# A change to a kernel

A Trainium2 kernel in raw Bass. Each change is traced through the code before it is run; then its result is given, and at the end why.

## The inputs

From the reference program:

~~~python
D_MODEL = 1024
BATCH = 1
SEQ = 512
DEPTH = 1
DEC_BATCH = 8
DEC_SEQ = 16
PAST_LEN = 512
CHUNK = 64
N_MEM = 256
EPS = 1e-6
GDN_HEADS = 4
GDN_DK = 128
GDN_DV = 128
GDN_CONV = 4
GDN_QK = GDN_HEADS * GDN_DK
GDN_V = GDN_HEADS * GDN_DV
GDN_CONV_DIM = 2 * GDN_QK + GDN_V
SC_DIM = 256
SC_GROUPS = 4
SC_CONV = 3
SB_HEADS = 4
SB_DH = 64
SB_W = SB_HEADS * SB_DH
SB_BLOCK = 128
D_MIX = GDN_V + SC_DIM + SB_W
IN_SIZES = (GDN_QK, GDN_QK, GDN_V, GDN_V, GDN_HEADS, GDN_HEADS,
            SC_DIM, SC_DIM, SC_DIM, SB_W, SB_W, SB_W)
D_IN = 2 * GDN_QK + 2 * GDN_V + 2 * GDN_HEADS + 3 * SC_DIM + 3 * SB_W
MEM_HEADS = 4
MEM_DH = 128
MEM_W = MEM_HEADS * MEM_DH
D_FF = 2816
FFN_CONV = 3
kernel_name = "hybrid_streaming_encoder_step"
F32 = jnp.float32
~~~

The reference program's inputs, by name, type and shape:

~~~text
x_prompt: float32 [1, 512, 1024]
x_sample: float32 [8, 16, 1024]
mem_prompt: float32 [1, 256, 1024]
state_gdn: float32 [1, 8, 4, 128, 128]
cache_gdn_conv: float32 [1, 8, 3, 1536]
cache_sc_conv: float32 [1, 8, 2, 256]
cache_sb_k: float32 [1, 8, 512, 4, 64]
cache_sb_v: float32 [1, 8, 512, 4, 64]
cache_mem_k: float32 [1, 8, 256, 4, 128]
cache_mem_v: float32 [1, 8, 256, 4, 128]
cache_ffn_conv: float32 [1, 8, 2, 2816]
norm_mix_g: float32 [1, 1024]
w_in: float32 [1, 1024, 3592]
gdn_conv_w: float32 [1, 4, 1536]
gdn_A_log: float32 [1, 4]
gdn_dt_bias: float32 [1, 4]
gdn_norm_g: float32 [1, 128]
sc_conv_w: float32 [1, 3, 256]
sc_norm_g: float32 [1, 256]
sb_norm_g: float32 [1, 256]
w_mix_out: float32 [1, 1024, 1024]
norm_mem_g: float32 [1, 1024]
mem_in_norm_g: float32 [1, 1024]
w_mq: float32 [1, 1024, 512]
w_mk: float32 [1, 1024, 512]
w_mv: float32 [1, 1024, 512]
mq_norm_g: float32 [1, 128]
mk_norm_g: float32 [1, 128]
w_mo: float32 [1, 512, 1024]
norm_ffn_g: float32 [1, 1024]
w_gate: float32 [1, 1024, 2816]
w_up: float32 [1, 1024, 2816]
ffn_conv_w: float32 [1, 3, 2816]
w_down: float32 [1, 2816, 1024]
~~~

## The kernel

This version passes the check below. Parts that the changes do not touch are left out, as marked.

~~~python
# ... lines 1 to 6 stand in the diff
ACT = mybir.ActivationFunctionType
AX = mybir.AxisListType
P = 128
D_MODEL, SEQ, DEC_BATCH, DEC_SEQ, PAST_LEN = 1024, 512, 8, 16, 512
KD = D_MODEL // P
TOK = SEQ + DEC_BATCH * DEC_SEQ
PT = SEQ // P
NT = TOK // P
HALF = TOK // 2
N_MEM, EPS = 256, 1e-6
HEADS, DK = 4, 128
GDN_DIM = 3 * HEADS * DK
SC_DIM, SB_W, SB_DH = 256, 256, 64
D_IN = 3592
D_FF = 2816
FT = D_FF // P
GAB = 2048
# ... lines 24 to 29 stand in the diff
BLOCK = 64
LM_RING = 10
X_PARTS = 4
SAMPLE_LEVELS = 4
LANE_SIZES = (("w8", 64), ("cacheT", 288), ("cacheS", 32), ("gmk", 128), ("gcw", 48), ("scw", 6), ("gout", 8), ("gmq", 1),
              ("dtb", 4), ("alog", 4))
# ... lines 36 to 41 left out
EARLY = 1152
# ... lines 43 to 48 left out
CQ = R3 + 16 * TOK * 4
KT = CQ + 2 * TOK * 4
YB = KT + 2 * TOK * 4
TILE = 2048
# ... lines 53 to 55 left out
def hybrid_step(nc, A, O):
    ctx = ExitStack()
    with ctx:
        at_r5 = [R5]
        def at(name, shape, offset, dt=F32):
            return nc.alloc_sbuf_tensor_at(name, shape, dt, offset=offset)
        def keep(name, shape, dt=F32):
            n = 4
            for s in shape[1:]:
                n *= s
            t = at(name, shape, at_r5[0], dt)
            at_r5[0] += (n + 31) // 32 * 32
            return t
        def sem(name):
            return ctx.enter_context(nc.semaphore(name))
        def spread(ap, axis, shape):
            return ap.unsqueeze(axis).to_broadcast(shape)
# ... lines 73 to 76 left out
        scr = [at(f"scr{n}", [P, HEADS, P], R0 + 2048 * n) for n in range(10)]
# ... lines 78 to 98 left out
        mkraw = [at(f"mkraw{n}", [P, 2, 512], R1 + 12288 + 4096 * n if n < 7 else EARLY) for n in range(DEC_BATCH)]
        kmT = [at(f"kmT{n}", [P, HEADS, N_MEM], EARLY + 4096 * n if n < 3 else R5 + 3328 + 4096 * (n - 3) if n < 5
# ... lines 101 to 103 left out
        smp_vn, smp_o = [at(f"smp{n}", [P, HEADS, P], R1 + TILE * (4 + n)) for n in range(2)]
        rsrc = [[at(f"rsrc{n}{m}", [P, HEADS, P], CQ + TILE * (2 * n + m)) for m in range(2)] for n in range(2)]
        sqG = [at(f"sqG{n}", [P, TOK], CQ + TOK * 4 * n) for n in range(2)]
# ... lines 107 to 114 stand in the diff
        wraw = [at(f"wraw{n}", [P, BLK], R2 + BLK * 4 * n) for n in range(3)]
        wlo = [at(f"wlo{n}", [P, BLK], R2 + BLK * 4 * n, F32R) for n in range(3)]
        whi_gate = at("whi_gate", [P, BLK], EARLY + 4096, F32R)
        whi = [at(f"whi{n}", [P, BLK], R2 + BLK * 4 * (3 + n), F32R) for n in range(2)]
        qkvz = at("qkvz", [P, 16, TOK], R3)
# ... lines 120 to 157 left out
        ident = keep("ident", [P, P])
        ones = keep("ones", [P, P])
# ... lines 160 to 167 left out
        own8 = keep("own8", [P, DEC_BATCH])
# ... lines 169 to 171 left out
        epsc = keep("epsc", [P, 1])
        nA = keep("nA", [P, HEADS])
# ... lines 174 to 178 left out
        gmk, gcw, scw = lane("gmk", DK), lane("gcw", 12, 4), lane("scw", 2, 3)
        gout, gmq, dtb, alog = lane("gout", 8), lane("gmq", 1), lane("dtb", HEADS), lane("alog", HEADS)
        stat = keep("stat", [P, 3, 40])
        gains = keep("gains", [P, 2, KD])
        mstat = keep("mstat", [P, 4, NT, HEADS])
        gba = keep("gba", [P, NT, 8])
# ... lines 185 to 191 stand in the diff
        etotS = keep("etotS", [P, HEADS, DEC_BATCH])
        cst = keep("cst", [P, 12, 27])
        scst = keep("scst", [P, 2, 18])
# ... lines 195 to 199 left out
        bank = [ctx.enter_context(nc.psum_tensor(f"bank{b}", [P, 512], F32)) for b in range(8)]
        bank_full = [sem(f"bank_full{b}") for b in range(8)]
        bank_free = [sem(f"bank_free{b}") for b in range(8)]
        w_loaded = [sem(f"w_loaded{n}") for n in range(3)]
# ... lines 204 to 211 stand in the diff
            "max_ready", "prob_ready", *[f"mc_loaded{n}" for n in range(DEC_BATCH)],
            *[f"mv_loaded{n}" for n in range(DEC_BATCH)], "om_hi", "qz_ready", "ffn_conv", "ffn_silu", "ahi_ready",
            "alo_ready", "out_sb", "out_mk", "out_mv", "out_rows", "out_frows", "out_pstate", "out_sstate",
            "out_y", "dve_chain", "act_chain", "pool_chain")}
        def flat(t):
            return t[:, :, :].rearrange("p a b -> p (a b)")
# ... lines 218 to 232 left out
        def tri(i):
            return uptri if i < PT else up16
# ... lines 235 to 239 left out
        use = {}
# ... lines 241 to 245 left out
        def filled(eng, key):
            b, n = use[key]
            eng.wait_ge(bank_full[b], n)
            return b
        def evacuated(eng, key):
            b, n = use[key]
            eng.wait_ge(bank_free[b], n)
# ... lines 253 to 258 left out
        def lo_cut(eng, i):
            mine = sum(on_dve(j) == on_dve(i) for j in range(i + 1))
            eng.wait_ge(s["w_lo_dve" if on_dve(i) else "w_lo_ready"], mine)
        def passed(eng, key):
            kind, what = ends[key]
            if kind == "bank":
                filled(eng, what)
            else:
                eng.wait_ge(s["kstep"], what)
# ... lines 268 to 276 left out
        B_SC, B_SX = [cols(A["w_in"], SCOL + SC_DIM * n) for n in (1, 2)]
        B_QKV = [cols(A["w_in"], 256 * n) for n in range(6)]
        B_Z = [cols(A["w_in"], 256 * n) for n in (6, 7)]
        B_SB = cols(A["w_in"], SCOL)
# ... lines 281 to 293 left out
        NI = 20
        SB_ITEMS = [("p", h, i) for h in (0, 1) for i in range(PT)] + [("s", p, None) for p in range(4)] \
            + [("p", h, i) for h in (2, 3) for i in range(PT)]
        N_S = 2 * PT
        TILES_AT = [list(range(NT)) if l < SAMPLE_LEVELS else list(range(PT)) for l in range(LEVELS)]
        GN = (4, 5, 6, 7, 0, 1, 2, 3)
        UNITS = [(name, i, c, h) for name, i in [("sC", B_SC), ("sx", B_SX)] + [(("qkv", n), b) for n, b in enumerate(B_QKV)]
                 for c in range(2) for h in range(2)]
        EVENTS = NI + DEEP
# ... lines 303 to 308 stand in the diff
        block = ctx.enter_context(nc.Block())
        @block.tensor
        def _(pe):
            T = nc.tensor
            def take(key, long=False, at=None):
                at = "long" if long else at or ring[0]
                b = rings[at][ring_at[at] % len(rings[at])]
                ring_at[at] += 1
                turns[b] += 1
                use[key] = (b, turns[b])
                if turns[b] > 1:
                    pe.wait_ge(bank_free[b], turns[b] - 1)
                return b
            def done(ins, key):
                ins.then_inc(bank_full[use[key][0]], 1)
            def step(ins, key):
                ins.then_inc(s["kstep"], 1)
# ... lines 326 to 344 left out
            def across_half(name, i, h):
# ... lines 346 to 348 left out
                for c in range(2):
                    b = take((name, c, h))
                    for k in range(KD):
                        cs = slice(c * P, (c + 1) * P)
# ... lines 353 to 359 left out
            def unit(name, i, c, h, at="bulk"):
# ... lines 361 to 363 left out
                hs, cs = slice(h * HALF, (h + 1) * HALF), slice(c * P, (c + 1) * P)
# ... lines 365 to 373 left out
            def fill():
                unit(*next(fills), at="few")
# ... lines 376 to 401 left out
            def rows_tiles(name, half, blks, left, ts):
# ... lines 403 to 405 left out
                for i in blks:
# ... lines 407 to 409 left out
                    for b, t in zip(bs, ts):
                        tt = slice(t * P, (t + 1) * P)
# ... lines 412 to 530 left out
            pe.wait_ge(s["w8_ready"], 2)
# ... lines 532 to 539 left out
            def turn_gates():
# ... lines 541 to 543 left out
                for t in range(NT):
                    ins = T.transpose(bank[b][:, 8 * t:8 * t + 8], gT[0:8, t * P:(t + 1) * P], ident[0:8, 0:8])
                done(ins, ("gates", 2))
            def turn_keys():
                for t in range(NT):
                    evacuated(pe, ("ck", 0, t))
                for hp in range(2):
                    for g, ts in enumerate(((0, 1, 2, 3), (4,))):
                        b = take(("kT", hp, g))
# ... lines 553 to 558 stand in the diff
                unit(name, i, c, h)
# ... lines 560 to 565 stand in the diff
                    for hp in range(2):
                        for g in range(2):
# ... lines 568 to 572 left out
                    turn_values(back)
                if valued is not None:
# ... lines 575 to 622 stand in the diff
                        ins = T.matmul(packed(b)[half64(g), h, :], left[half64(g), h, :], right[half64(g), h, :],
                                       start=True, stop=True)
                return ins
            def turn_vk(i):
                tt = slice(i * P, (i + 1) * P)
                for name, f0 in (("Vt", 8), ("Kt", 4)):
                    b = take((name, i))
                    for h in range(HEADS):
                        ins = T.transpose(bank[b][:, h * P:(h + 1) * P], qkvz[:, f0 + h, tt], ident[:, :])
# ... lines 632 to 722 left out
            for i in range(PT):
                tt = slice(i * P, (i + 1) * P)
# ... lines 725 to 781 left out
            def memory_rows(name, blks, part, bs, behind=lambda kk: None):
                lo_cut(pe, blks[part])
                wh, wl = wv(whi, blks[part]), wv(wlo, blks[part])
                for kk in range(4):
                    k = 4 * part + kk
                    for t in range(2):
                        o, tt = bank[bs[t]][:, :], slice(t * P, (t + 1) * P)
# ... lines 789 to 1068 left out
        def _(pool):
            G = nc.gpsimd
            chain = [0]
            def link(ins):
                chain[0] += 1
                ins.then_inc(s["pool_chain"], 1)
                pool.wait_ge(s["pool_chain"], chain[0])
# ... lines 1076 to 1082 left out
            def cut_lo(i):
                pool.wait_ge(s["w_hi_ready"], i + 1)
                G.tensor_tensor(wv(wlo, i), wv(wraw, i), wv(whi, i).bitcast(F32), ALU.subtract)\
                    .then_inc(s["w_lo_ready"], 1)
# ... lines 1087 to 1165 left out
            for h in range(HEADS):
                if h >= 2:
                    filled(pool, ("dSs", h - 2, 1))
                G.tensor_tensor(vmask[h % 2][:, :, :], spread(smp_vn[:, h, :], 1, [P, DEC_BATCH, P]),
                                spread(own8[:, :], 2, [P, DEC_BATCH, P]), ALU.mult).then_inc(s["vm_ready"], 1)
# ... lines 1171 to 1181 left out
        def _(act_e):
# ... lines 1183 to 1185 left out
            def link(ins):
                chain[0] += 1
                ins.then_inc(s["act_chain"], 1)
                e.wait_ge(s["act_chain"], chain[0])
            def cut_hi(i):
                e.wait_ge(w_loaded[i % 3], 16 * (i // 3 + 1))
                if i == B_GU[0][0]:
                    filled(e, ("ms", PT, 1))
                elif i >= 2:
                    passed(e, i - 2)
                V(wv(whi, i), wv(wraw, i), ACT.Copy).then_inc(s["w_hi_ready"], 1)
            def rstd(col, n=1, width=D_MODEL, sem="rstd_ready"):
                link(V(stat[:, 1, col:col + n], stat[:, 0, col:col + n], ACT.Ln, bias=epsc[:, :], scale=1.0 / width))
                V(stat[:, 2, col:col + n], stat[:, 1, col:col + n], ACT.Exp, scale=-0.5).then_inc(s[sem], 1)
            def hi_part(kind, n, dst):
                for g in range(2):
                    b = filled(e, (kind, n, g))
                    V(dst[:, 4 * g:4 * g + 4], quad(b), ACT.Copy).then_inc(s["h_hi_ready"], 1)
# ... lines 1204 to 1207 left out
            V(whi[0][:, BLK // 2:BLK], wraw[0][:, BLK // 2:BLK], ACT.Copy).then_inc(s["w_hi_ready"], 1)
            e.wait_ge(s["gains_loaded"], 16)
            for p in range(X_PARTS):
                e.wait_ge(s[f"x_loaded{p}"], 16)
                for k in (2 * p, 2 * p + 1):
                    V(xhi[:, k, :], xT[:, k, :], ACT.Copy, scale=gains[:, 0, k:k + 1]).then_inc(s["xhi_ready"], 1)
                if p == 3:
                    e.wait_ge(s["sqs_ready"], 2)
                V(sqx[SQX[p]][:, :, :], xT[:, 2 * p:2 * p + 2, :], ACT.Square).then_inc(s["sqx_ready"], 1)
# ... lines 1217 to 1222 left out
            V(rx[:, :], rx[:, :], ACT.Exp, scale=-0.5).then_inc(s["rx_ready"], 1)
            for k in range(KD):
                e.wait_ge(s["hf_ready"], k + 1)
                V(hhi[:, k, :], xT[:, k, :], ACT.Copy).then_inc(s["hhi_ready"], 1)
# ... lines 1227 to 1229 left out
            V(w8hi[:, :, :], w8raw[:, :, :], ACT.Copy).then_inc(s["w8_ready"], 1)
# ... lines 1231 to 1235 left out
            def gate(ct):
                e.wait_ge(s["conv_done"], ct + 3)
                V(cb[ct % 2][:, PAD:PAD + TOK], qkvz[:, ct, :], ACT.Sigmoid).then_inc(s["sig_ready"], 1)
            def conv_half(ct, key, h):
                t = cb[ct % 2]
                b = filled(e, key)
                if h == 0:
                    V(t[:, PAD:PAD + HALF], bank[b][:, 0:HALF], ACT.Copy).then_inc(bank_free[b], 1)
                    return
                V(t[:, PAD + HALF:PAD + SEQ], bank[b][:, 0:SEQ - HALF], ACT.Copy)
                V(conv_s(t)[:, :, PAD:], bank[b][:, SEQ - HALF:HALF].rearrange("p (b t) -> p b t", b=DEC_BATCH),
                  ACT.Copy).then_inc(bank_free[b], 1)
# ... lines 1248 to 1262 stand in the diff
                w = (i + 1) * P if kind == "p" else 640
                if n >= DEEP:
# ... lines 1265 to 1267 left out
                    else:
                        passed(e, ("av", n - DEEP))
                for g, (c0, c1) in enumerate(((640 - w, 640),) if kind == "p" else ((0, 512), (512, 640))):
# ... lines 1271 to 1273 left out
                    V(att_m[n % DEEP][:, c0:c1], z, ACT.Sigmoid, scale=-scale).then_inc(bank_free[b], 1)
            def sb_turned(n):
                nb = SB_ITEMS[n][2] + 1 if SB_ITEMS[n][0] == "p" else 5
                for g in range(at_banks(n)):
                    b = filled(e, ("AT", n, g))
                    w = min(4, nb - 4 * g) * P
                    V(att_t[n % DEEP][:, 512 * g:512 * g + w], bank[b][:, 0:w], ACT.Copy).then_inc(bank_free[b], 1)
            def to_sbuf_half(dst, key, h):
                b = filled(e, key)
                V(dst[:, h * HALF:(h + 1) * HALF], bank[b][:, 0:HALF], ACT.Copy).then_inc(bank_free[b], 1)
            def to_sbuf(dst, keys):
                for h in range(2):
                    to_sbuf_half(dst, keys[h], h)
            b = filled(e, ("rcol", 0))
            V(rcol[:, :], bank[b][:, 0:8 * NT].rearrange("p (t e) -> p t e", e=8)[:, :, 0], ACT.Copy).then_inc(bank_free[b], 1)
            evacuated(e, ("rcol", 0))
            for t in range(NT):
                b = filled(e, ("ck", 0, t))
                V(ckv[:, t, :], bank[b][:, :], ACT.Copy, scale=rcol[:, t:t + 1]).then_inc(bank_free[b], 1)
# ... lines 1293 to 1298 stand in the diff
                        b = filled(e, ("kT", hp, g))
                        V(kT[:, hp, c0:c0 + w], bank[b][:, 0:w], ACT.Copy).then_inc(bank_free[b], 1)
            def to_yc(hp):
                b = filled(e, ("oc", hp))
                V(yc[:, hp, 0:SEQ], bank[b][:, :], ACT.Copy).then_inc(bank_free[b], 1)
            def samples_to_yc():
                b = filled(e, ("oc", 2))
                for h2 in range(2):
                    r = slice(64 * h2, 64 * h2 + 64)
# ... lines 1308 to 1311 left out
            def values_out(n):
# ... lines 1313 to 1316 left out
                V(ovs[x % 2][:, :], bank[b][:, 0:P], ACT.Copy).then_inc(bank_free[b], 1)
            for u, (name, i, c, h) in enumerate(UNITS):
# ... lines 1319 to 1323 left out
                elif name != "sx":
                    if h == 0 and ct < 2:
                        e.wait_ge(s["conv_done"], ct + 1)
                    elif h == 0:
                        e.wait_ge(s["silu_done"], ct - 1)
# ... lines 1329 to 1331 left out
                if u in EVENT_AT:
# ... lines 1333 to 1339 left out
                    if valued == N_S - 1:
                        e.wait_ge(s["conv_done"], 2)
                        to_yc(0)
                    if back == N_S + 3:
# ... lines 1344 to 1406 stand in the diff
            e.preload_act_table_set(LN_EXP)
            for l in range(1, LEVELS - 1):
                for i in TILES_AT[l]:
                    b = filled(e, ("Y", l, i))
                    V(Xb[i][:, :, :], packed(b), ACT.Copy).then_inc(bank_free[b], 1)
                if l == 4:
                    cut_hi(B_OUT[0][0])
            upper, lower = half64(0), half64(1)
            for i in range(PT):
                b = filled(e, ("X", LEVELS - 2, i))
                V(Xb[i][upper, :, :], packed(b)[upper, :, :], ACT.Copy).then_inc(bank_free[b], 1)
            for i in range(PT):
                b = filled(e, ("Y", LEVELS - 1, i))
                V(Xb[i][lower, :, :], packed(b)[lower, :, :], ACT.Copy, scale=-1.0).then_inc(bank_free[b], 1)
# ... lines 1421 to 1432 left out
            def vn_part(i):
                b = filled(e, ("vn", i))
                V((smp_vn if i == PT else scr[8 + i % 2])[:, :, :], quad(b), ACT.Copy).then_inc(bank_free[b], 1)
            def o_part(i):
                b = filled(e, ("o", i) if i < PT else ("oT", 0))
                V(qkvz[:, 0:HEADS, i * P:(i + 1) * P], quad(b), ACT.Copy).then_inc(bank_free[b], 1)
            def group_rms(n):
                if n >= 2:
                    e.wait_ge(s["y_ready"], n - 1)
                for h in range(2):
                    b = filled(e, ("gn", n, h))
                    V(rG[n % 2][:, h * HALF:(h + 1) * HALF], bank[b][:, 0:HALF], ACT.Ln, bias=epsc[:, :],
                      scale=1.0 / (DK if GN[n] < 4 else SB_DH)).then_inc(bank_free[b], 1)
                evacuated(e, ("gn", n, 1))
                V(rG[n % 2][:, :], rG[n % 2][:, :], ACT.Exp, scale=-0.5).then_inc(s["rf_ready"], 1)
            def y_hi(n):
                e.wait_ge(s["y_ready"], n + 1)
                V(mxhi[:, GN[n], :], mixed(GN[n]), ACT.Copy).then_inc(s["yhi_ready"], 1)
# ... lines 1451 to 1453 left out
            for i in range(PT):
# ... lines 1455 to 1461 left out
                elif i == 1:
                    b = filled(e, ("o", PT))
                    V(smp_o[:, :, :], quad(b), ACT.Copy).then_inc(bank_free[b], 1)
# ... lines 1465 to 1497 left out
            for t in range(2):
# ... lines 1499 to 1503 left out
                rstd(17 + 4 * t, HEADS, DK, sem="mk_rstd")
# ... lines 1505 to 1531 left out
            def soft(i):
# ... lines 1533 to 1535 left out
                for h in range(HEADS):
                    b = filled(e, ("ms", i, h // 2)) if h % 2 == 0 else b
                    ins = V(probs[i % 2][:, h, :], bank[b][:, (h % 2) * N_MEM:(h % 2 + 1) * N_MEM], ACT.Exp,
                            bias=mstat[:, 1, i, h:h + 1], scale=mscale, accum_out=mstat[:, 2, i, h:h + 1])
# ... lines 1540 to 1626 left out
        def _(dve):
            V = nc.vector
            chain = [0]
            def link(ins):
                chain[0] += 1
                ins.then_inc(s["dve_chain"], 1)
                dve.wait_ge(s["dve_chain"], chain[0])
            def cut_lo(i):
                dve.wait_ge(s["w_hi_ready"], i + 1)
                V.tensor_tensor(wv(wlo, i), wv(wraw, i), wv(whi, i).bitcast(F32), ALU.subtract)\
                    .then_inc(s["w_lo_dve"], 1)
# ... lines 1638 to 1650 left out
            def hidden_lo(k):
                dve.wait_ge(s["hhi_ready"], k + 1)
                V.tensor_tensor(hlo[:, k, :], xT[:, k, :], hhi[:, k, :].bitcast(F32), ALU.subtract).then_inc(s["hlo_ready"], 1)
            def token_lo(k):
                dve.wait_ge(s["xhi_ready"], k + 1)
                V.scalar_tensor_tensor(out=xlo[:, k, :], in0=xT[:, k, :], scalar=gains[:, 0, k:k + 1],
                                       in1=xhi[:, k, :].bitcast(F32), op0=ALU.mult, op1=ALU.subtract).then_inc(s["xlo_ready"], 1)
# ... lines 1658 to 1670 left out
            dve.wait_ge(s["w_hi_ready"], 1)
            V.tensor_tensor(wlo[0][:, first:BLK], wraw[0][:, first:BLK], whi[0][:, first:BLK].bitcast(F32), ALU.subtract)\
                .then_inc(s["w_lo_dve"], 1)
# ... lines 1674 to 1707 left out
            for h in range(2):
                b = filled(dve, ("gates", h))
                V.tensor_copy(gT[:, h * HALF:(h + 1) * HALF], bank[b][0:8, 0:HALF]).then_inc(bank_free[b], 1)
# ... lines 1711 to 1732 left out
            def gdn_conv(ct):
                t = cb[ct % 2]
                if ct >= 2:
                    dve.wait_ge(s["silu_done"], ct - 1)
# ... lines 1737 to 1739 left out
                conv(t, qkvz[:, ct, :], gcw[:, ct, :], 4, cst[:, ct, :], 3).then_inc(s["conv_done"], 1)
            def silu(ct):
# ... lines 1742 to 1758 stand in the diff
                pads(t, cacheS[:, c, :], 2)
                for h in range(2):
                    evacuated(dve, ("sC", c, h))
                b = filled(dve, keys[0])
                V.tensor_tensor(t[:, PAD:PAD + HALF], bank[b][:, 0:HALF], scC[:, c, 0:HALF], ALU.mult)\
                    .then_inc(bank_free[b], 1)
                b = filled(dve, keys[1])
                V.tensor_tensor(t[:, PAD + HALF:PAD + SEQ], bank[b][:, 0:SEQ - HALF], scC[:, c, HALF:SEQ], ALU.mult)
# ... lines 1767 to 1771 left out
                conv(t, yb[:, c, :], scw[:, c, :], 3, scst[:, c, :], 2).then_inc(s["conv_done"], 1)
            def gate_yb(c, h):
                b = filled(dve, ("sB", c, h))
                hs = slice(h * HALF, (h + 1) * HALF)
                V.tensor_tensor(yb[:, c, hs], yb[:, c, hs], bank[b][:, 0:HALF], ALU.mult).then_inc(bank_free[b], 1)
            def weights(n):
# ... lines 1778 to 1789 left out
                mr = m[:, 640 - w:640][:, ::-1]
                link(V.tensor_tensor_scan(mr, mr, ones[:, 0:1].to_broadcast([P, w]), 1.0, ALU.mult, ALU.mult))
# ... lines 1792 to 1808 stand in the diff
                    cut_lo(i + 1)
# ... lines 1810 to 1815 stand in the diff
                    gdn_conv(ct)
                if u in EVENT_AT and EVENT_AT[u] < NI:
# ... lines 1818 to 1848 stand in the diff
            for i in range(NT):
                tt = slice(i * P, (i + 1) * P)
                if i + 1 < NT:
                    decay_part(i + 1)
                dve.wait_ge(s["small_exp"], i + 1)
                V.tensor_tensor(bege[:, i, :], bege[:, i, :], beta[:, i, :], ALU.mult)
                dve.wait_ge(s["dtu_ready"], i + 1)
                d = scr[8 + i % 2][:, :, :]
                b = filled(dve, ("qk", i))
# ... lines 1858 to 1874 stand in the diff
            def vk_part(i):
                b = filled(dve, ("Vt", i))
                slots = (smp_v, smp_kb, smp_kd) if i == PT else (scr[i % 2], scr[2 + i % 2], scr[4 + i % 2])
                if 2 <= i < PT:
                    filled(dve, ("dS", i - 2))
                V.tensor_tensor(slots[0][:, :, :], quad(b), spread(beta[:, i, :], 2, [P, HEADS, P]), ALU.mult)\
# ... lines 1881 to 1886 left out
            def turn_blocks(i):
                V.transpose(flat(Xb[i]), flat(XTb[i])).then_inc(s["xb_ready"], 1)
# ... lines 1889 to 1891 left out
            for l in range(1, LEVELS - 1):
                if l == 1:
                    gate_yb(1, 0)
                for i in TILES_AT[l]:
                    b = filled(dve, ("dX", l, i))
                    if l < last_level(i):
                        V.tensor_tensor(XTb[i][:, :, :], XTb[i][:, :, :], packed(b), ALU.subtract).then_inc(bank_free[b], 1)
# ... lines 1899 to 1970 left out
            def add_res(name, half, t):
                b = filled(dve, (name, half, t))
                c = slice(512 * half, 512 * half + 512)
                V.tensor_tensor(xres[:, t, c], xres[:, t, c], bank[b][:, :], ALU.add).then_inc(bank_free[b], 1)
# ... lines 1975 to 2176 left out
def kernel(**inputs):
# ... lines 2178 to 2184 left out
    for name, a in given.items():
        arrays[f"in_{name}"] = _np.ascontiguousarray(a)
        A[name] = nc.dram_tensor(f"in_{name}", a.shape, F32, kind="ExternalInput").ap()
# ... lines 2188 to 2197 left out
~~~

## The check

Each version is built for the chip and then run in the instruction-level simulator with its race detector on. The run must end, and the outputs must be finite and agree with the reference within bounds. A version can fail by a data race, a semaphore race, a deadlock, NaN or inf, wrong values, a read of memory that it has not written, or a refusal by the build. The simulator fills memory that was never written with NaN and refuses most reads of bytes that still belong to an earlier tile.

## Change 1, to the kernel above

~~~diff
--- before.py
+++ after.py
@@ -1,6 +1,7 @@
 import concourse.bass as bass
 from concourse import mybir
 from contextlib import ExitStack
+import math
 F32 = mybir.dt.float32
 F32R = mybir.dt.float32r
 ALU = mybir.AluOpType
@@ -24,6 +25,7 @@
 SCOL = GAB + 2 * HEADS
 CKCOL = SCOL + 3 * SC_DIM + SB_W
 PAD = 3
+RMAX = 14.0
 RING = 6
 BLK = 2048
 LEVELS = 7
@@ -107,8 +109,7 @@
         rG = [at(f"rG{n}", [P, TOK], KT + TOK * 4 * n) for n in range(2)]
         mxhi = at("mxhi", [P, KD, TOK], R3 + 4 * TOK * 4, F32R)
         mxlo = at("mxlo", [P, KD, TOK], R1, F32R)
-        sqA = [at(f"sqA{n}", [P, TOK], EARLY + 2560 * n) for n in range(2)]
-        rA = [at(f"rA{n}", [P, TOK], EARLY + 5120 + 2560 * n) for n in range(2)]
+        sqA = [at(f"sqA{n}", [P, TOK], EARLY + 2560 * n) for n in range(4)]
         gT = at("gT", [8, TOK], YB)
         sqM = [at(f"sqM{n}", [P, TOK], R3 + 30720 + 2560 * n) for n in range(2)]
         rM = [at(f"rM{n}", [P, TOK], R3 + 35840 + 2560 * n) for n in range(2)]
@@ -185,7 +186,10 @@
         beta = keep("beta", [P, NT, HEADS])
         gdec = keep("gdec", [P, NT, HEADS])
         gtmp = keep("gtmp", [P, 4, NT, HEADS])
-        gcs = keep("gcs", [P, NT, 3, HEADS])
+        gcs = keep("gcs", [P, NT, 4, HEADS])
+        lnr = keep("lnr", [P, NT, 8])
+        ratio = keep("ratio", [P, NT, HEADS])
+        gown = keep("gown", [P, HEADS, DEC_BATCH])
         kdec = keep("kdec", [P, NT, HEADS])
         bege = keep("bege", [P, NT, HEADS])
         etot = keep("etot", [P, NT, HEADS])
@@ -204,8 +208,8 @@
         s = {n: sem(n) for n in (
             "eps_ready", "ident_ready", "consts", "small_loaded", "gains_loaded", *[f"x_loaded{n}" for n in range(X_PARTS)], "ones_ready", "xhi_ready", "xlo_ready", "sqx_ready", "sqs_ready", "rx_ready",
             "hf_ready", "hhi_ready", "hlo_ready", "mrow_loaded", "memT_loaded", "mem_hi", "mem_lo", "mk_rstd", "pz_ready", "rstd_ready", "xn_ready", "h_hi_ready",
-            "w_hi_ready", "w_lo_ready", "w_lo_dve", "w8_ready", "kstep", "conv_done", "sig_ready", "silu_done", "sq_ready", "rinv_ready",
-            "l2_done", "gates", "gates_act", "rhs_ready", "dif_ready", "dt_ready", "dtu_ready", "small_exp",
+            "w_hi_ready", "w_lo_ready", "w_lo_dve", "w8_ready", "kstep", "conv_done", "sig_ready", "silu_done", "sq_ready", "sq_summed",
+            "l2_ready", "ratio_act", "ratio_ready", "decay_row", "decay_src", "beta_src", "gates", "gates_act", "dif_ready", "dt_ready", "dtu_ready", "small_exp",
             "lt_ready", "xt0_ready", "xb_ready", "xt_zero", "lb_ready", "lm_ready", "kd_ready", *[f"vc_loaded{n}" for n in range(DEC_BATCH)],
             *[f"kc_loaded{n}" for n in range(DEC_BATCH)], "yb_ready", "apart_zero", "apart_ready", "A_ready", "q_blocks", "past_ready", "st_loaded", "vm_ready", "sqf_ready", "rf_ready", "y_ready",
             "yhi_ready", "ylo_ready", "xres_loaded", "gm_loaded", "f_loaded", "qsq_ready", "qr_ready", "qm_ready",
@@ -303,6 +307,8 @@
         FIRST_EVENT = 3
         EVENT_AT = {FIRST_EVENT + e * (len(UNITS) - 1 - FIRST_EVENT) // (EVENTS - 1): e for e in range(EVENTS)}
         assert len(EVENT_AT) == EVENTS
+        SQUARE_AT = {u: c for c, u in enumerate((22, 23, 24, 25, 27, 28, 29, 30))}
+        SUMS_AT = {26: (0, 1, 2, 3), 31: (4, 5, 6, 7)}
         FILL = [(("z", n), b, c, h) for n, b in enumerate(B_Z) for c in range(2) for h in range(2)] \
             + [("sB", B_SB, c, h) for c in range(2) for h in range(2)]
         LM_ORDER = [(l, i) for l in range(1, LEVELS - 1) for i in TILES_AT[l]]
@@ -553,6 +559,19 @@
                         for j, t in enumerate(ts):
                             ins = T.transpose(bank[b][:, j * P:(j + 1) * P], ckv[:, t, hp * P:(hp + 1) * P], ident[:, :])
                         done(ins, ("kT", hp, g))
+            def square_sums(cs):
+                if cs[0] == 0:
+                    take(("l2", 0), long=True)
+                b = use[("l2", 0)][0]
+                for c in cs:
+                    pe.wait_ge(s["sq_ready"], c + 1)
+                    for t in range(NT):
+                        ins = T.matmul(bank[b][:, 8 * t + c:8 * t + c + 1], sqA[c % 4][:, t * P:(t + 1) * P], ones[:, 0:1],
+                                       start=True, stop=True)
+                if cs[-1] == 7:
+                    done(ins, ("l2", 0))
+                else:
+                    ins.then_inc(s["sq_summed"], 1)
             pe.wait_ge(s["consts"], 1)
             ring[0] = "woven"
             for u, (name, i, c, h) in enumerate(UNITS):
@@ -560,6 +579,8 @@
                 if u == 1:
                     turn_gates()
                     turn_keys()
+                if u in SUMS_AT:
+                    square_sums(SUMS_AT[u])
                 if u not in EVENT_AT:
                     continue
                 if EVENT_AT[u] == 0:
@@ -575,48 +596,42 @@
                     values(valued)
                 if scored is not None:
                     scores(scored)
-            def squares(c):
-                pe.wait_ge(s["sq_ready"], c + 1)
-                for h in range(2):
-                    b = take(("l2", c, h))
-                    done(T.matmul(bank[b][:, 0:HALF], ones[:, :], sqA[c % 2][:, h * HALF:(h + 1) * HALF],
-                                  start=True, stop=True), ("l2", c, h))
             ring[0] = "gdn"
-            for c in range(8):
-                if c % 2 == 0:
-                    fill()
-                squares(c)
-            pe.wait_ge(s["gates"], 1)
             def decay_rows(i):
                 b = take(("gcol", i))
                 T.matmul(bank[b][:, 0:4], (uptri if i < PT else up16)[:, :], gdec[:, i, :], start=True, stop=True)
+                if i == PT:
+                    T.matmul(bank[b][:, 8:8 + HEADS * DEC_BATCH], ones[:, :], flat(gown), start=True, stop=True)
                 done(T.matmul(bank[b][:, 4:8], (ones if i < PT else same16)[:, :], gdec[:, i, :],
                               start=True, stop=True), ("gcol", i))
-                pe.wait_ge(s["rhs_ready"], 2 * i + 1)
+                pe.wait_ge(s["decay_src"], i + 1)
                 b = take(("grow", i))
                 done(T.matmul(bank[b][:, :], ones[:, :], flat(rsrc[i % 2][0]), start=True, stop=True), ("grow", i))
+            def key_products(i):
+                tt = slice(i * P, (i + 1) * P)
+                for name, f0 in (("kk", 4), ("qk", 0)):
+                    b = take((name, i))
+                    for h in range(HEADS):
+                        ins = T.matmul(bank[b][:, h * P:(h + 1) * P], qkvz[:, 4 + h, tt], qkvz[:, f0 + h, tt],
+                                       start=True, stop=True)
+                    done(ins, (name, i))
+            def beta_rows(i):
+                pe.wait_ge(s["beta_src"], i + 1)
+                b = take(("brow", i))
+                done(T.matmul(bank[b][:, :], ones[:, :], flat(rsrc[i % 2][1]), start=True, stop=True), ("brow", i))
+            for n in range(3):
+                fill()
+            pe.wait_ge(s["gates"], 1)
             decay_rows(0)
             for i in range(NT):
-                tt = slice(i * P, (i + 1) * P)
                 fill()
                 if i + 1 < NT:
                     decay_rows(i + 1)
-                if i == 0:
-                    pe.wait_ge(s["l2_done"], 8)
-                b = take(("kk", i))
-                for h in range(HEADS):
-                    ins = T.matmul(bank[b][:, h * P:(h + 1) * P], qkvz[:, 4 + h, tt], qkvz[:, 4 + h, tt],
-                                   start=True, stop=True)
-                done(ins, ("kk", i))
-                b = take(("qk", i))
-                for h in range(HEADS):
-                    ins = T.matmul(bank[b][:, h * P:(h + 1) * P], qkvz[:, 4 + h, tt], qkvz[:, h, tt],
-                                   start=True, stop=True)
-                done(ins, ("qk", i))
-                pe.wait_ge(s["rhs_ready"], 2 * i + 2)
-                b = take(("brow", i))
-                done(T.matmul(bank[b][:, :], ones[:, :], flat(rsrc[i % 2][1]), start=True, stop=True), ("brow", i))
+                key_products(i)
+                beta_rows(i)
             fill()
+            fill()
+            pe.wait_ge(s["silu_done"], 12)
             def by_block(b, left, right):
                 for h in range(HEADS):
                     for g in range(2):
@@ -1248,15 +1263,13 @@
             def to_conv(ct, keys):
                 conv_half(ct, keys[0], 0)
                 conv_half(ct, keys[1], 1)
-            def l2(c):
-                for h in range(2):
-                    b = filled(e, ("l2", c, h))
-                    if c >= 2 and h == 0:
-                        e.wait_ge(s["l2_done"], c - 1)
-                    ins = V(rA[c % 2][:, h * HALF:(h + 1) * HALF], bank[b][:, 0:HALF], ACT.Ln, bias=epsc[:, :])
-                    ins.then_inc(bank_free[b], 1)
-                evacuated(e, ("l2", c, 1))
-                V(rA[c % 2][:, :], rA[c % 2][:, :], ACT.Exp, scale=-0.5).then_inc(s["rinv_ready"], 1)
+            def square(c):
+                if c == 0:
+                    passed(e, ("av", N_S + 3))
+                e.wait_ge(s["silu_done"], c + 1)
+                if c >= 4:
+                    e.wait_ge(s["sq_summed"], 1)
+                V(sqA[c % 4][:, :], qkvz[:, c, :], ACT.Square).then_inc(s["sq_ready"], 1)
             scale = SB_DH ** -0.5
             def sb_in(n):
                 kind, x, i = SB_ITEMS[n]
@@ -1293,6 +1306,9 @@
             cut_hi(B_SC)
             for c in range(2):
                 to_sbuf(cq[:, c, :], [(("cq", 0), c, h) for h in range(2)])
+            def z_out(f):
+                n, c, h = f // 4, f // 2 % 2, f % 2
+                to_sbuf_half(qkvz[:, 12 + 2 * n + c, :], (("z", n), c, h), h)
             def keys_out():
                 for hp in range(2):
                     for g, (c0, w) in enumerate(((0, SEQ), (SEQ, P))):
@@ -1344,63 +1360,73 @@
                         samples_to_yc()
                 if h == 1 and ct >= 1:
                     gate(ct - 1)
+                if u in SQUARE_AT:
+                    square(SQUARE_AT[u])
+            z_out(0)
             gate(11)
             to_yc(1)
             e.preload_act_table_set(LN_EXP)
-            def row_sources(i):
+            def decay_source(i):
+                if i >= 2:
+                    filled(e, ("grow", i - 2))
+                for h in range(HEADS):
+                    ins = V(rsrc[i % 2][0][:, h, :], tri(i)[:, :], ACT.Copy, scale=gdec[:, i, h:h + 1])
+                ins.then_inc(s["decay_row"], 1)
+            def beta_source(i):
                 if i >= 2:
                     filled(e, ("brow", i - 2))
                 for h in range(HEADS):
-                    ins = V(rsrc[i % 2][0][:, h, :], tri(i)[:, :], ACT.Copy, scale=gdec[:, i, h:h + 1])
-                ins.then_inc(s["rhs_ready"], 1)
-                for h in range(HEADS):
-                    ins = V(rsrc[i % 2][1][:, h, :], ident[:, :], ACT.Copy, scale=beta[:, i, h:h + 1])
-                ins.then_inc(s["rhs_ready"], 1)
-            def z_out(f):
-                n, c, h = f // 4, f // 2 % 2, f % 2
-                to_sbuf_half(qkvz[:, 12 + 2 * n + c, :], (("z", n), c, h), h)
-            z_out(0)
-            for c in range(8):
-                l2(c)
-                if c == 3:
-                    cut_hi(B_Z[1])
-                if c % 2 and c < 7:
-                    z_out((c + 1) // 2)
-                if c == 5:
-                    e.wait_ge(s["gates"], 1)
-                    filled(e, ("z", NI - 1, 0))
-                    row_sources(0)
-                if c == 1:
-                    evacuated(e, ("gates", 2))
-                    e.wait_ge(s["gates_act"], 1)
-                    V(gtmp[:, 0], gba[:, :, 0:4], ACT.Exp, scale=-1.0)
-                    link(V(gtmp[:, 1], gtmp[:, 3], ACT.Abs))
-                    link(V(gtmp[:, 1], gtmp[:, 1], ACT.Exp, scale=-1.0))
-                    V(gtmp[:, 1], gtmp[:, 1], ACT.Ln, bias=ones[:, 0:1])
-                    V(nA[:, :], alog[:, :], ACT.Exp).then_inc(s["gates_act"], 1)
-            cut_hi(B_SB)
+                    ins = V(rsrc[i % 2][1][:, h, :], ident[:, :], ACT.Copy, scale=ratio[:, i, h:h + 1])
+                ins.then_inc(s["beta_src"], 1)
+            evacuated(e, ("gates", 2))
+            e.wait_ge(s["gates_act"], 1)
+            V(gtmp[:, 0], gba[:, :, 0:4], ACT.Exp, scale=-1.0)
+            link(V(gtmp[:, 1], gtmp[:, 3], ACT.Abs))
+            link(V(gtmp[:, 1], gtmp[:, 1], ACT.Exp, scale=-1.0))
+            V(gtmp[:, 1], gtmp[:, 1], ACT.Ln, bias=ones[:, 0:1])
+            V(nA[:, :], alog[:, :], ACT.Exp).then_inc(s["gates_act"], 1)
+            b = filled(e, ("l2", 0))
+            V(flat(lnr), bank[b][:, 0:8 * NT], ACT.Ln, bias=epsc[:, :]).then_inc(bank_free[b], 1)
+            e.wait_ge(s["gates"], 1)
+            filled(e, ("z", NI - 1, 0))
+            decay_source(0)
+            e.wait_ge(s["l2_ready"], 1)
+            V(ratio[:, :, :], ratio[:, :, :], ACT.Exp, scale=-0.5).then_inc(s["ratio_act"], 1)
+            cut_hi(B_Z[1])
+            decay_source(1)
+            z_out(1)
+            e.wait_ge(s["ratio_ready"], 1)
+            beta_source(0)
+            beta_source(1)
             def blocks_out(i):
                 e.wait_ge(s["lt_ready"], i + 1)
                 for g in range(2):
                     ins = V(LTb[i][half64(g), :, :], LT[i][half64(g), :, half64(g)], ACT.Copy)
                 ins.then_inc(s["lb_ready"], 1)
-            row_sources(1)
             for i in range(NT):
-                e.wait_ge(s["dif_ready"], 2 * i + 1)
+                evacuated(e, ("gcol", i))
                 V(kdec[:, i, :], gcs[:, i, 2, :], ACT.Exp)
-                V(bege[:, i, :], gcs[:, i, 0, :], ACT.Exp).then_inc(s["small_exp"], 1)
-                e.wait_ge(s["dif_ready"], 2 * i + 2)
+                V(bege[:, i, :], gcs[:, i, 3, :], ACT.Exp)
+                if i < PT:
+                    ins = V(etot[:, i, :], gcs[:, i, 1, :], ACT.Exp)
+                else:
+                    ins = V(etotS[:, :, :], etotS[:, :, :], ACT.Exp)
+                ins.then_inc(s["small_exp"], 1)
+                e.wait_ge(s["dif_ready"], i + 1)
                 V(scr[4 + i % 2][:, :, :], scr[4 + i % 2][:, :, :], ACT.Exp).then_inc(s["dt_ready"], 1)
                 if i >= 2:
                     e.wait_ge(s["lt_ready"], i - 1)
                 b = filled(e, ("grow", i))
                 V(scr[6 + i % 2][:, :, :], quad(b), ACT.Exp).then_inc(bank_free[b], 1)
                 if i + 2 < NT:
-                    row_sources(i + 2)
-                if i < 4:
-                    z_out(4 + i)
+                    decay_source(i + 2)
+                    beta_source(i + 2)
+                z_out(2 + i)
+                if i == 1:
+                    cut_hi(B_SB)
                 if i >= 1:
                     blocks_out(i - 1)
+            z_out(2 + NT)
             blocks_out(PT)
             for j in range(4):
                 V(qkvz[:, 12 + j, :], qkvz[:, 12 + j, :], ACT.Silu)
@@ -1742,17 +1768,6 @@
                 dve.wait_ge(s["sig_ready"], ct + 1)
                 V.tensor_tensor(qkvz[:, ct, :], qkvz[:, ct, :], cb[ct % 2][:, PAD:PAD + TOK], ALU.mult)\
                     .then_inc(s["silu_done"], 1)
-            def square(c):
-                if c < 2:
-                    passed(dve, ("av", N_S + 3))
-                    dve.wait_ge(s["silu_done"], c + 1)
-                if c >= 2:
-                    filled(dve, ("l2", c - 2, 1))
-                V.tensor_tensor(sqA[c % 2][:, :], qkvz[:, c, :], qkvz[:, c, :], ALU.mult).then_inc(s["sq_ready"], 1)
-            def unit_norm(c):
-                dve.wait_ge(s["rinv_ready"], c + 1)
-                V.scalar_tensor_tensor(out=qkvz[:, c, :], in0=qkvz[:, c, :], scalar=DK ** -0.5 if c < 4 else 1.0,
-                                       in1=rA[c % 2][:, :], op0=ALU.mult, op1=ALU.mult).then_inc(s["l2_done"], 1)
             def short_conv(c):
                 keys = [("sx", c, h) for h in range(2)]
                 t = cb[c]
@@ -1792,17 +1807,27 @@
                 V.tensor_tensor(a[:, 640 - w:640], a[:, 640 - w:640], m[:, 641 - w:641], ALU.mult)\
                     .then_inc(s["A_ready"], 1)
             def beta_decay():
-                evacuated(dve, ("gates", 2))
-                V.tensor_tensor(gtmp[:, 3], gba[:, :, 4:8], spread(dtb[:, :], 1, [P, NT, HEADS]), ALU.add)\
-                    .then_inc(s["gates_act"], 1)
                 dve.wait_ge(s["gates_act"], 2)
                 link(V.tensor_scalar(gtmp[:, 0], gtmp[:, 0], 1.0, None, ALU.add))
                 V.reciprocal(beta[:, :, :], gtmp[:, 0])
                 link(V.tensor_scalar(gtmp[:, 2], gtmp[:, 3], 0.0, None, ALU.max))
                 link(V.tensor_tensor(gtmp[:, 2], gtmp[:, 2], gtmp[:, 1], ALU.add))
-                V.scalar_tensor_tensor(out=gdec[:, :, :], in0=gtmp[:, 2], scalar=-1.0,
-                                       in1=spread(nA[:, :], 1, [P, NT, HEADS]), op0=ALU.mult, op1=ALU.mult)\
-                    .then_inc(s["gates"], 1)
+                link(V.scalar_tensor_tensor(out=gdec[:, :, :], in0=gtmp[:, 2], scalar=-1.0,
+                                            in1=spread(nA[:, :], 1, [P, NT, HEADS]), op0=ALU.mult, op1=ALU.mult))
+                V.tensor_tensor(gown[:, :, :], spread(gdec[:, PT, :], 2, [P, HEADS, DEC_BATCH]),
+                                spread(own8[:, :], 1, [P, HEADS, DEC_BATCH]), ALU.mult).then_inc(s["gates"], 1)
+            def log_norms():
+                evacuated(dve, ("l2", 0))
+                link(V.tensor_tensor(ratio[:, :, :], lnr[:, :, 4:8], lnr[:, :, 0:4], ALU.subtract))
+                V.tensor_scalar(lnr[:, :, 0:4], lnr[:, :, 0:4], -0.5, -0.5 * math.log(DK), ALU.mult, ALU.add)
+                V.tensor_scalar(lnr[:, :, 4:8], lnr[:, :, 4:8], -0.5, None, ALU.mult).then_inc(s["l2_ready"], 1)
+            def query_norm(i):
+                dve.wait_ge(s["decay_row"], i + 1)
+                dve.wait_ge(s["l2_ready"], 1)
+                for h in range(HEADS):
+                    ins = V.scalar_tensor_tensor(out=rsrc[i % 2][0][:, h, :], in0=ident[:, :], scalar=lnr[:, i, h:h + 1],
+                                                 in1=rsrc[i % 2][0][:, h, :], op0=ALU.mult, op1=ALU.add)
+                ins.then_inc(s["decay_src"], 1)
             for u, (name, i, c, h) in enumerate(UNITS):
                 ct = (u - 8) // 2
                 if c == 0 and h == 0:
@@ -1810,6 +1835,9 @@
                 if u == 1:
                     b = filled(dve, ("gates", 2))
                     V.tensor_copy(flat(gba), bank[b][:, 0:8 * NT]).then_inc(bank_free[b], 1)
+                    evacuated(dve, ("gates", 2))
+                    V.tensor_tensor(gtmp[:, 3], gba[:, :, 4:8], spread(dtb[:, :], 1, [P, NT, HEADS]), ALU.add)\
+                        .then_inc(s["gates_act"], 1)
                 if h == 1 and name == "sx":
                     short_conv(c)
                 elif h == 1 and ct >= 0:
@@ -1818,31 +1846,32 @@
                     weights(EVENT_AT[u])
                 if h == 1 and ct >= 1:
                     silu(ct - 1)
-                if u == len(UNITS) - 2:
-                    square(0)
-                    square(1)
             silu(11)
-            for c in range(8):
-                if c == 5:
-                    cut_lo(B_Z[1])
-                unit_norm(c)
-                if c + 2 < 8:
-                    square(c + 2)
-                if c == 1:
-                    beta_decay()
-            dve.wait_ge(s["l2_done"], 8)
+            beta_decay()
+            log_norms()
+            query_norm(0)
+            dve.wait_ge(s["ratio_act"], 1)
+            V.scalar_tensor_tensor(out=ratio[:, :, :], in0=ratio[:, :, :], scalar=DK ** 0.5, in1=beta[:, :, :],
+                                   op0=ALU.mult, op1=ALU.mult).then_inc(s["ratio_ready"], 1)
+            cut_lo(B_Z[1])
+            query_norm(1)
             dve.wait_ge(s["out_sb"], 64)
             passed(dve, ("av", NI - 1))
             def decay_part(i):
                 b = filled(dve, ("gcol", i))
-                V.tensor_copy(gcs[:, i, 0:2, :].rearrange("p a h -> p (a h)"), bank[b][:, 0:8]).then_inc(bank_free[b], 1)
-                evacuated(dve, ("gcol", i))
-                V.tensor_tensor(gcs[:, i, 2, :], gcs[:, i, 1, :], gcs[:, i, 0, :], ALU.subtract).then_inc(s["dif_ready"], 1)
+                link(V.tensor_tensor(gcs[:, i, 0, :], bank[b][:, 0:4], lnr[:, i, 4:8], ALU.subtract))
+                V.tensor_tensor(gcs[:, i, 3, :], bank[b][:, 0:4], lnr[:, i, 4:8], ALU.add)
+                V.tensor_tensor(gcs[:, i, 2, :], bank[b][:, 4:8], gcs[:, i, 0, :], ALU.subtract)
+                if i < PT:
+                    ins = V.tensor_copy(gcs[:, i, 1, :], bank[b][:, 4:8])
+                else:
+                    ins = V.tensor_copy(flat(etotS), bank[b][:, 8:8 + HEADS * DEC_BATCH])
+                ins.then_inc(bank_free[b], 1)
                 b = filled(dve, ("grow", i))
                 if i >= 2:
                     dve.wait_ge(s["dtu_ready"], i - 1)
                 for h in range(HEADS):
-                    ins = V.tensor_scalar(scr[4 + i % 2][:, h, :], bank[b][:, h * P:(h + 1) * P], gcs[:, i, 0, h:h + 1], 0.0,
+                    ins = V.tensor_scalar(scr[4 + i % 2][:, h, :], bank[b][:, h * P:(h + 1) * P], gcs[:, i, 0, h:h + 1], RMAX,
                                           ALU.subtract, ALU.min)
                 ins.then_inc(s["dif_ready"], 1)
             decay_part(0)
@@ -1858,17 +1887,15 @@
                 V.tensor_tensor(qkD[i][:, :, :], quad(b), d, ALU.mult).then_inc(bank_free[b], 1)
                 b = filled(dve, ("kk", i))
                 V.tensor_tensor(LT[i][:, :, :], quad(b), d, ALU.mult).then_inc(bank_free[b], 1)
+                if i + 2 < NT:
+                    query_norm(i + 2)
                 evacuated(dve, ("kk", i))
                 b = filled(dve, ("brow", i))
                 V.tensor_tensor(LT[i][:, :, :], LT[i][:, :, :], quad(b), ALU.mult).then_inc(bank_free[b], 1)
                 evacuated(dve, ("grow", i))
                 er = scr[6 + i % 2]
-                if i < PT:
-                    V.tensor_copy(etot[:, i, :], er[:, :, P - 1])
-                else:
-                    V.tensor_copy(etotS[:, :, :], er[:, :, :].rearrange("p h (b t) -> p h b t", b=DEC_BATCH)[:, :, :, DEC_SEQ - 1])
                 V.tensor_tensor(qkvz[:, 0:HEADS, tt], qkvz[:, 0:HEADS, tt], er[:, :, :], ALU.mult).then_inc(s["lt_ready"], 1)
-                if i == 0:
+                if i == 2:
                     cut_lo(B_SB)
             gate_yb(0, 0)
             gate_yb(0, 1)
~~~

### Trace

1. The hunks, in order.
- `import math`, `RMAX = 14.0`.
- `sqA` goes from two buffers to four at EARLY + 2560*n; `rA` goes.
- `gcs` gains a fourth column; `lnr`, `ratio` and `gown` are new in the `keep` area.
- Semaphores `rinv_ready`, `l2_done` and `rhs_ready` go; `sq_summed`, `l2_ready`, `ratio_act`, `ratio_ready`, `decay_row`, `decay_src` and `beta_src` come.
- `SQUARE_AT` and `SUMS_AT` are new.
- PE: `square_sums` on a `long` bank at u = 26 and 31; `squares` goes; `decay_rows`, `key_products`, `beta_rows` and the fills are rearranged.
- ACT: `square` inside the unit loop; row sources split; `z_out` and `cut_hi` calls moved; `etot` and `etotS` become exponentials here.
- DVE: `unit_norm` goes; `log_norms` and `query_norm` come; `decay_part` adds the logs; `cut_lo(B_SB)` moves to i == 2.

2. Space. `sqA` ends at 1152 + 4*2560 = 11392, which is where the second `rA` ended. `keep` grows by 64 (`gcs` 240, padded 256, to 320) + 160 + 96 + 128 = 448 bytes. The total is not printed; growth is small.

3. Do squares overwrite live bytes? `square(0)` on ACT runs `passed(e, ("av", N_S + 3))`, the same key that the old DVE `square` used, and that covers sqA0 and sqA1. sqA2 and sqA3 take the bytes of `rA`, formerly first written after `to_yc(1)`. The printed lines show no user of those bytes between av 11 and the end of the loop; other occupants are left out. Open, but with no printed conflict.

4. Order of squares and sums. Squares 0..3 run at u = 22..25, 4..7 at u = 27..30. Each waits `silu_done` c+1; `silu(7)` runs at u = 25 (ct = 8), before square 7 at u = 30. PE at u = 26 waits `sq_ready` 4, which ACT gives at u = 25 without needing later PE work. Square 4 reuses sqA0 and waits `sq_summed` 1, given at u = 26 on the last of 20 matmuls. At u = 31 PE waits `sq_ready` 8. There is no cycle.

5. The `l2` bank. One take and one `done`, so the turn count stays whole. Columns 8t+c for t 0..4 and c 0..7 fill 0:40, exactly what ACT reads into `flat(lnr)`. Every matmul has `start=True`; the Trainium skill's PSUM page says this clears bits, not data, and nothing accumulates here. Could the take at u = 26 block? The `long` ring also serves `oc`, and `oc` 1 is released only after the loop. With one long bank this would hang; with two, `l2` follows `oc` 2, evacuated by `samples_to_yc` in the loop. The ring list is left out, so this cannot be settled from the page.

6. Gates. DVE increments `gates_act` at u == 1, after `evacuated` covers `gba`; ACT waits 1, increments, and DVE waits 2. `gdec` is linked before `gown` reads it, and `gates` fires on `gown`. `dtb` comes from the lanes that also hold `w8`, whose use leads to the gates bank. DVE reads `own8` behind PE's `consts` wait by way of the unit banks.

7. Algebra. `ratio` = Lk − Lq is linked before `lnr` is overwritten. Then `lnr[0:4]` = ln rq including DK^-0.5, and `lnr[4:8]` = ln rk. Exp(−0.5·ratio)·DK^0.5·beta = beta·rk/rq. `grow` holds g_j + ln rq_j; subtracting gcs0 = g_p − ln rk_p gives both norms in `d`. qk·d is right, and kk·d·`brow` gives beta_j·rk_j·rk_p. gcs2 = total − g + ln rk for `kdec`, and gcs3 = g + ln rk for `bege`. `er` carries rq onto q. Is the clamp harmful? EPS bounds ln rk by 6.9 and ln rq by 4.5, 11.4 in sum, below 14, so a valid entry is never clipped; e^14 is finite for entries to be masked.

8. `etot`. It can no longer come from `er`, which now carries rq; gcs1 is exponentiated instead. For i = PT, `gown` through `ones` gives the total per sample in columns 8:40, in the (h, b) order of `etotS`. gcs1 at PT is unwritten, and ACT reads it only for i < PT. `small_exp` rides on the last Exp, and DVE waits it before `lt_ready`, so consumers behind DVE are ordered.

9. DVE visibility. gcs0 is linked before the gcs2 subtraction and the per-partition scalar use. `query_norm` waits `l2_ready` for `lnr`. ACT waits `evacuated(e, ("gcol", i))`, raised by DVE's last write of that group. Each DVE instruction takes one PSUM input, which is legal.

10. Removed `l2_done` waits. Raw q and k reach PE behind `sq_ready` 8, which follows `silu_done` 8; V waits the new `silu_done` 12 before the transposes. DVE scales q after `filled` of qk(i), and ACT's squares are finished behind `l2`.

11. `rsrc` slots. `decay_source(2)` waits grow(0), which implies `query_norm(0)` is done; `beta_source(2)` waits brow(0). First writes follow `filled(e, ("z", NI - 1, 0))`, as the aliasing over cq and kT needs.

12. Main loop by hand. Prelude: `query_norm(0)` and `(1)` follow `decay_source(0)` and `(1)`. PE iteration 0: f3, rows(1) at `decay_src` 2, kk, qk, brow(0) at `beta_src` 1. ACT iteration 0 waits `dif_ready` 1, frees grow(0), then does `decay_source(2)`, `beta_source(2)` and `z_out(2)`. DVE iteration 0 meets `query_norm(2)` after `decay_row` 3, which ACT gives ahead of its brow(0) wait. Iteration 2 repeats this; iteration 4 has no sources left and evacuates f6, then `z_out(7)` follows.

13. Fills. 3+5+2 = 10, as before (4+5+1); `z_out` covers 0..7. f3 needs an earlier `few` bank: with two banks it is f1's, released in the prelude. With one it would wait on z_out(2), behind brow(0), and hang; the ring is left out. `z_out(0)` now precedes `to_yc(1)`, safe unless `few` reuses `oc` 1's bank, again unprinted.

14. Weight cuts. f4 needs `cut_lo(B_Z[1])`, done before the DVE loop. `cut_hi(B_SB)` at ACT i == 1 needs f3's end, issued in PE iteration 0; `cut_lo(B_SB)` at DVE i == 2 comes after it; f8 is after the loop. This closes.

15. Weighing. No printed line shows a fault. The riskiest new access is sqA2/sqA3 in the former `rA` bytes, guarded by `passed(e, ("av", N_S + 3))`; the rest of the risk is a hang if the `long` or `few` ring is too small or shared. The forecast is a pass.

Verdict before the run: it passes the check (chance of passing: 69 in 100).

### Result

The version failed with a data race.

~~~text
RaceCondition: Single-core race (core 0)
READ(qkvz_179) without proper synchronization with prior op WRITE(qkvz_179) which is Activation instruction #283, but this READ is only synchronized with Activation instructions through #282.
Prior Instruction I-8236 : ACT Activation wait:S[bank_full0]>=17 out=[dt.float32@qkvz_179_set+9600:[[10240, 128], [1, 320]]] in=[dt.float32@bank0_set:[[512, 128], [1, 320]], 0, 1, 0] func=ActivationFunctionType.Copy  update:S[bank_free0]++1
Current Instruction I-8248 : ACT Activation out=[dt.float32@qkvz_179_set+9600:[[10240, 128], [1, 640]]] in=[dt.float32@qkvz_179_set+9600:[[10240, 128], [1, 640]], 0, 1, 0] func=ActivationFunctionType.Silu 
~~~

## Trying a fix

Both instructions are ACT's. The write, Activation #283, copies bank0 to `qkvz` at element 9600 = 15*640, 320 columns: slot 15, first half, which is `z_out(6)` (n = 1, c = 1, h = 0). The read is the in-place `ACT.Silu` for j = 3. Before the change `z_out(7)` ended at i = 3, so later waits covered it. Now `z_out(2 + i)` puts `z_out(6)` at i = 4, behind the Exp that frees `grow` 4, and `z_out(2 + NT)` after that. The `lt_ready` 5 wait in `blocks_out(PT)` proves only ACT work up to that Exp, #282. `z_out(7)`, the other half of slot 15, has the same gap. Slots 12 to 14 are covered. ACT must observe the release of its last z copy before the Silus; as in `group_rms`, that covers earlier copies and keeps the new order.

~~~diff
--- before.py
+++ after.py
@@ -1429,4 +1429,5 @@
             z_out(2 + NT)
             blocks_out(PT)
+            evacuated(e, (("z", 1), 1, 1))
             for j in range(4):
                 V(qkvz[:, 12 + j, :], qkvz[:, 12 + j, :], ACT.Silu)
~~~

The wait names the bank turn of fill 7, whose only release is ACT's own `z_out(7)`, already issued, so it cannot hang. `z_out(6)` comes earlier on the same engine and is covered too. A later release of that bank needs PE's `take`, which waits for the counted one, so no semaphore race follows. No space or count changes. What remains is a later fault behind the first, perhaps in left-out users of `etot`, `etotS` or unscaled k; a pass is likelier. Chance of passing: 80 in 100.

The patched version passed the check.

The run confirms the cause: one wait on ACT clears the message, and no second fault shows; the patched version was not run on a chip. The patch cures the fault and keeps every hunk of the change. It orders slightly more than the fault needs: the Silus of slots 12 to 14, already covered, also wait for `z_out(7)`. Placed ahead of the j = 3 Silu alone, the same wait would serve; that place was not run.

## Why change 1 failed

The rule comes from the message: a later Activation that reads what an earlier one wrote needs a completed wait or an explicit drain that covers the write, program order on ACT notwithstanding. Before the change `if i < 4: z_out(4 + i)` kept the last copy ahead of the final Exp, so the wait on `lt_ready` in `blocks_out(PT)` covered every z row.

Chip harm is unclear: the Trainium skill reports stale back-to-back same-engine reads, gone on DVE after one intervening op, whereas eight Activations separate this pair.

The trace in hindsight. Step 13 stopped short: "`z_out` covers 0..7" is true but was checked as a count and against bank rings only. It asked who frees the banks and never who next reads rows 12 to 15. Step 12 even followed the moved calls to the end, "evacuates f6, then `z_out(7)` follows", and stopped just before `for j in range(4)`, whose Silus are printed in the same hunk. Step 9 tested visibility between neighbours on DVE, but no step did so for these rows on ACT.

Hence "No printed line shows a fault" in step 15 does not hold. The hangs raised in steps 5 and 13 did not decide the result: the patched version passes with those fills and that `l2` take unchanged.

To carry over. When evacuations are moved later on an engine that then reads the same rows itself, find the newest instruction of that engine that the waits before that read, taken together, prove finished; each moved write must lie at or before it, or be covered by a wait or an explicit drain added for it.
